# A change to a kernel

A Trainium2 kernel in raw Bass. Each change is traced through the code before it is run; then its result is given, and at the end why.

## The inputs

From the reference program:

~~~python
D_MODEL = 1024
BATCH = 1
SEQ = 256
DEPTH = 2
HEAD_DIM = 64
BLOCK = 128
A_Q_HEADS = 8
A_KV_HEADS = 2
A_WINDOW = 128
B_Q_HEADS = 8
B_KV_HEADS = 2
CMP_LEN = 32
CMP_STRIDE = 16
CMP_HIDDEN = 128
SLC_LEN = 64
N_SLC = 16
N_LOCAL_SLC = 2
B_WINDOW = 512
D_FF = 2816
CONV_WIDTH = 3
ROPE_THETA = 10000.0
EPS = 1e-6
TINY = 1e-30
A_WIDTH = A_Q_HEADS * HEAD_DIM
A_KV_WIDTH = A_KV_HEADS * HEAD_DIM
B_WIDTH = B_Q_HEADS * HEAD_DIM
B_KV_WIDTH = B_KV_HEADS * HEAD_DIM
N_NSA_GATES = 3 * B_Q_HEADS
IN_SIZES = (A_WIDTH, A_KV_WIDTH, A_KV_WIDTH,
            B_WIDTH, B_KV_WIDTH, B_KV_WIDTH, B_KV_WIDTH, B_KV_WIDTH, B_KV_WIDTH, B_KV_WIDTH,
            N_NSA_GATES, D_MODEL, D_MODEL)
IN_COLS = sum(IN_SIZES)
MIX_WIDTH = D_MODEL
ATTN_HEADS = 8
ATTN_HEAD_DIM = 64
ATTN_DIM = ATTN_HEADS * ATTN_HEAD_DIM
CONV_DIM = D_MODEL // 4
POOL_WINDOWS = (2, 4, 8, 16)
N_POOL_GROUPS = len(POOL_WINDOWS)
POOL_DIM = D_MODEL // 4
POOL_GD = POOL_DIM // N_POOL_GROUPS
Q_BLOCK = 128
def setup_inputs(seed=0):
    out = dict(first_inputs(seed))
    for name, value in second_inputs(seed + 1).items():
        if name != "x":
            out[name + "_2"] = value
    return out
def setup_inputs(seed=0):
    import zlib
    import numpy as np
    out = dict(_drawn_inputs(seed))
    spreads = {}
    factors = {'cmp_b1': 4.194, 'ffn_conv_b': 3.927, 'pool_scale_2': 4.378}
    for name, (base, spread) in spreads.items():
        noise = np.random.default_rng([zlib.crc32(name.encode()), seed]).standard_normal(out[name].shape)
        drawn = base * np.exp(spread * noise) if base else spread * noise
        out[name] = __import__('jax').numpy.asarray(drawn.astype(out[name].dtype))
    for name, factor in factors.items():
        out[name] = (out[name] * factor).astype(out[name].dtype)
    return out
~~~

## The kernel

This version passes the check below. Parts that the changes do not touch are left out, as marked.

~~~python
from contextlib import ExitStack
import numpy as np
import concourse.bass as bass
from concourse import mybir
F32 = mybir.dt.float32
F32R = mybir.dt.float32r
I32 = mybir.dt.int32
ALU = mybir.AluOpType
ACT = mybir.ActivationFunctionType
AX_X = mybir.AxisListType.X
ds = bass.ds
P = 128
S = 256
# ... lines 14 to 26 left out
RING, RAW = 4, 3
# ... lines 28 to 69 left out
EARLY = 4
BRANCH = [("mix", 0), ("gate", 4), ("mix", 1), ("gate", 5), ("mix", 2), ("gate", 6), ("gate", 7), ("mix", 3)]
SKEW = 4
RINGP = 5
class Plan:
# ... lines 75 to 96 left out
    def token_major(self, groups, skew):
        n, c0, base = len(groups), self.chunks, self.passes
        def done(i, th):
            return base + i + 1 + (skew if th and i >= n - skew else 0)
        for i, (_, ks) in enumerate(groups):
            self.size.append(len(ks) * HALF)
            self.loads.append((1, 1))
            self.free.append(("pass", done(i, 1)))
        self.chunks += n
        self.passes += n + skew
        return dict(c=c0, groups=groups, skew=skew, late=n - skew < n // 2, half=(done(n // 2 - 1, 0), done(n // 2 - 1, 1)),
                    last=(done(n - 1, 0), done(n - 1, 1)))
# ... lines 109 to 115 left out
    def first_block(self):
# ... lines 117 to 120 left out
        p["early"], p["cmp"] = [], []
        for j in range(EARLY):
            p["early"].append(self.wide(2))
            if j < 2:
                p["cmp"].append(self.wide(1))
        p["branch"] = [(kind, x, *self.wide(4 if kind == "mix" else 2)) for kind, x in BRANCH]
        p["mix_tile"] = [t for kind, _, _, t in p["branch"] if kind == "mix"]
# ... lines 128 to 139 left out
PLAN = Plan()
# ... lines 141 to 149 left out
MAPS = [(u, 0) for u in range(6)] + [(u, b) for u in range(6) for b in (1, 2)]
LAST_MAP = list(range(6)) + [7 + 2 * u for u in range(6)]
def build(nc, a, out):
# ... lines 153 to 238 left out
    bank = [ctx.enter_context(nc.psum_tensor(f"bank{n}", [P, 512], F32)) for n in range(8)]
# ... lines 240 to 252 left out
    act_seq, dve_seq, pool_seq = sem("act_seq"), sem("dve_seq"), sem("pool_seq")
# ... lines 254 to 266 left out
    cmp_z, cmp_x, cmp_e, cmp_p = sem("cmp_z"), sem("cmp_x"), sem("cmp_e"), sem("cmp_p")
    cmp_t, cmp_t_out = sem("cmp_t"), sem("cmp_t_out")
    scores_ready, nmax_ready, exp_ready, inv_ready = sem("scores_ready"), sem("nmax_ready"), sem("exp_ready"), sem("inv_ready")
    probs_ready, pt_ready, pt_out, pv_done = sem("probs_ready"), sem("pt_ready"), sem("pt_out"), sem("pv_done")
# ... lines 271 to 278 left out
    sc_ready, pool_in, pool_sum = sem("sc_ready"), sem("pool_in"), sem("pool_sum")
# ... lines 280 to 282 left out
    def slot_free(eng, c):
        if c >= RING:
            kind, n = PLAN.free[c - RING]
            eng.wait_ge({"sum": sum_ready, "pass": pass_done, "value": value_done}[kind], n)
# ... lines 287 to 320 left out
    PLACED = {p["early"][3][1] + m: 2 + m for p in PLAN.one for m in range(2)}
# ... lines 322 to 325 left out
        return bank[EXTRA[t] if t in EXTRA else PLACED.get(t, t % 4)]
    def gate_place(j):
        if j == 3:
            return tm[:, :, :]
        return SGE[:, 2 * j:2 * j + 2, :] if j < EARLY else SG[:, 2 * (j % 2):2 * (j % 2) + 2, :]
# ... lines 331 to 351 left out
    def _(sp):
# ... lines 353 to 372 left out
        def panel(c, w_, c0):
            v = w_[:, c0:c0 + 256].rearrange("(k p) n -> p k n", p=P)
# ... lines 375 to 383 left out
        def gate(L, j, c):
# ... lines 385 to 394 left out
        for L, p in enumerate(PLAN.one):
            n = 2 * L
            for s, (c, _) in enumerate(p["in"]):
# ... lines 398 to 402 left out
                elif s == 6:
# ... lines 404 to 418 left out
            for j in range(EARLY):
                gate(L, j, p["early"][j][0])
# ... lines 421 to 425 left out
            for kind, x, c, _ in p["branch"]:
                if kind == "gate":
                    gate(L, x, c)
# ... lines 429 to 438 left out
        for L, p in enumerate(PLAN.two):
            n = 2 * DEPTH + 3 * L
            def ffn(f, n_):
                for j, (c, _) in enumerate(p["up"][f]):
                    two(c, [a[nm][L, f, :, j * P:j * P + P] for nm in ("ffn_w_gate_2", "ffn_w_up_2")])
                    if j == 6:
                        gains(n_)
# ... lines 446 to 463 left out
    def _(act):
# ... lines 465 to 472 left out
        def split_to(c, part=1):
            while cut[0] < min(2 * c + part + 1, 2 * PLAN.chunks):
                c_, part_ = cut[0] // 2, cut[0] % 2
                cut[0] += 1
                if part_ == 0:
                    act.wait_ge(landed[c_ % RAW], PLAN.landed(c_))
                    slot_free(act, c_)
                elif PLAN.loads[c_][1]:
                    act.wait_ge(rest_landed[c_ % RAW], PLAN.landed(c_, 1))
                x, y = parts(c_)[part_]
                f(whi[c_ % RING][:, x:y], raw[:, c_ % RAW, x:y], ACT.Copy).then_inc(whi_ready, 1)
# ... lines 484 to 534 left out
                else:
                    f(hsA[:, 4 * dh:4 * dh + 4, th * P:th * P + P], hT, ACT.Copy).then_inc(hi_ready, 1)
        def token_major(n, tiles):
            stage = STAGES[n - 1]
            steps = len(stage["groups"])
            for i in range(steps - stage["skew"] + 1):
                split_to(stage["c"] + i + 3)
                if i == min(steps // 2, steps - stage["skew"]):
                    act.preload_act_table_set("natural_log_exp_and_others")
                    act.wait_ge(tile_out, tiles)
                    first_square(n, 0)
                    if not stage["late"]:
                        first_square(n, 1)
            return stage["c"] + steps - stage["skew"] + 4
        act.dma_start(gain0[:, :], a["attn_pre_gain"][0:1, :]).then_inc(g2_in, 16)
        act.preload_act_table_set("natural_log_exp_and_others")
        for th in range(2):
            act.wait_ge(x_in[th], 16)
            for dh in range(2):
                square(X[:, th, half(dh)], th, 4 + dh)
            rsqrt(0, th, 1, 1.0)
            if th == 0:
                split_to(0, 0)
                high(0, 0)
                split_to(0)
        split_to(1)
        high(0, 1)
        split_to(2)
        for t in range(2):
            low_copy(t)
        act.wait_ge(angles_ready, 1)
        f(sinT[:, :], ang[:, 3, :], ACT.Sin)
        f(cosT[:, :], ang[:, 3, :], ACT.Sin, scale=0.5).then_inc(tables_ready, 1)
# ... lines 568 to 574 stand in the diff
                    n = c - 7
                    act.wait_ge(cmp_in, 2 * L + n + 1)
                    f(RH[:, n, :, 0:30], PB[:, n, 0:480].rearrange("p (k c) -> p k c", c=30), ACT.Copy).then_inc(cmp_hi, 1)
                if c in (10, 12):
                    t = p["cmp"][c // 2 - 5][1]
                    act.wait_ge(sum_ready, t + 1)
                    f(low[0:4 * N_CMP, t % 4, 0:P], tile_bank(t)[0:4 * N_CMP, P:2 * P], ACT.Copy).then_inc(low_ready, 1)
                elif c == 8:
                    act.wait_ge(value_done, 2 * L + 2)
                    for b in range(2):
                        f(V1[:, :, b, :], bank[4 + b][:, 0:3 * P].rearrange("p (n k) -> p n k", k=P), ACT.Copy).then_inc(value_out, 1)
                    for b in range(2):
                        f(gates[:, b, :], bank[4 + b][:, 3 * P:VCOLS], ACT.Sigmoid).then_inc(gates_ready, 1)
                    low_copy(t0 + 12)
                elif c not in (6, 7):
                    t = p["early"][(c - 9) // 2][1] if c > 8 else t0 + 2 * c
                    if t:
                        low_copy(t)
                        low_copy(t + 1)
                if early:
                    split_to(c0 + c + 3)
                if c == 4:
                    act.wait_ge(params_ready, 1)
                    for h in range(2):
                        ins = f(w2cur[:, h, :], w2all[:, L, 0, :], ACT.Copy)
                    ins.then_inc(cur_ready, 1)
                for n, (t, place) in enumerate(KEYS):
                    if rope_step(t) == c:
                        act.wait_ge(rope_done, 11 * L + ROPE.index(t) + 1)
                        f(KSW[HD:P, n, :], U1[0:HD, place, :], ACT.Copy)
                        f(KSW[0:HD, n, :], U1[HD:P, place, :], ACT.Copy).then_inc(kswap_done, 1)
                if c in (10, 12):
                    split_to(c0 + c + 3)
# ... lines 608 to 610 left out
                    if n == 0:
                        f(HC[:, :], x, ACT.Gelu_apprx_tanh, bias=b1).then_inc(cmp_hid, 1)
                    else:
                        f(HCV[:, :, 0:N_CMP].rearrange("p (g r) c -> p g r c", g=2),
                          x.rearrange("p (g c) -> p g c", g=2).unsqueeze(2).broadcast_to([P, 2, 4, N_CMP]),
                          ACT.Gelu_apprx_tanh, bias=b1).then_inc(cmp_hid, 1)
            third, fourth = p["early"][2][1], p["early"][3][1]
            low_copy(third)
            act.preload_act_table_set("natural_log_exp_and_others")
            low_copy(third + 1)
            act.wait_ge(cmp_kv, L + 1)
            act.wait_ge(rope_done, 11 * L + len(ROPE))
            for e in range(2):
                r = slice(HD * e, HD * e + HD)
                ins = f(KC[r, :, N_CMP * e:N_CMP * e + N_CMP], bank[6][r, 0:30].rearrange("p (g c) -> p g c", g=2), ACT.Copy)
            ins.then_inc(cmp_kv_out, 1)
            split_to(p["early"][3][0] + 2)
            done = len(MAPS) * L
            for i in range(len(MAPS) + SKEW + 3):
                m = i - SKEW - 2
                if m == len(MAPS) - 1:
                    low_copy(p["fill"])
                if m in LAST_MAP:
                    o = LAST_MAP.index(m)
                    act.wait_ge(pv_done, done + m + 1)
                    dst, src = o_places(o)
                    f(dst(0), src, ACT.Copy).then_inc(o_hi, 1)
                m = i - SKEW
                if m == len(MAPS) + 1:
                    low_copy(p["fill"] + 1)
                    split_to(p["early"][3][0] + 3)
                if 0 <= m < len(MAPS):
                    act.wait_ge(pt_ready, done + m + 1)
# ... lines 644 to 650 stand in the diff
                    u, br = MAPS[i]
                    nh = len(UNITS[u][2])
                    keys = 512 // nh
                    s_ = st[:, i % RINGP]
                    act.wait_ge(nmax_ready, done + i + 1)
                    if br == 0:
                        f(s_[:, 2, 0:nh], s_[:, 2, 0:nh], ACT.Exp)
                    for x in range(nh):
                        p_ = PB[:, i % RINGP, x * keys:(x + 1) * keys]
                        ins = f(p_, p_, ACT.Exp, bias=s_[:, 0, x:x + 1], scale=-1.0, accum_out=s_[:, 1, x:x + 1])
# ... lines 661 to 667 stand in the diff
                    split_to(p["early"][3][0] + 3, 0)
            def sigmoids(j):
                g_ = gate_place(j)
                for n in range(2):
                    f(g_[:, n, :], g_[:, n, :], ACT.Sigmoid).then_inc(sg_ready, 1)
            for j in range(EARLY):
                if 0 < j < 3:
                    low_copy(p["fill"] + 1 + j)
                if j == 0:
                    act.wait_ge(tile_out, fourth + 2)
                sigmoids(j)
            def mixed_hi(x):
                for m in range(2):
                    j = 2 * x + m
# ... lines 682 to 691 stand in the diff
                        split_to(c + 3)
                if n_ < 2:
                    split_to(c + 3)
                if kind == "gate":
                    act.wait_ge(tile_out, t + 2)
                    sigmoids(x)
                if kind == "gate" and x == 6:
                    mixed_hi(2)
            mixed_hi(3)
            nxt = token_major(n0 + 1, p["up"][0][1])
            norm(n0 + 1, nxt)
            act.preload_act_table_set("gelu_apprx_tanh_and_others")
            for j, (c, t) in enumerate(p["up"]):
                s = j % 2
                for n in range(2):
                    low_copy(t + n)
                    split_to(c + 3, n)
                    if n == 0 and j:
                        act.wait_ge(conv_ready, 44 * L + 2 * j)
                        y = CB[:, 1 - s, 0, :]
                        f(y, y, ACT.Gelu_apprx_tanh).then_inc(act_ready, 1)
                for n in range(2):
                    act.wait_ge(tile_out, t + n + 1)
                    if j >= 2:
                        act.wait_ge(hid_ready, KF * L + j - 1)
                    k = L * 44 + j + 22 * n
                    f(CB[:, s, n, :], UB[:, s, n, 2:S + 2], ACT.Identity,
                      scale=convT[:, 2, k:k + 1], bias=convT[:, 3, k:k + 1]).then_inc(c0_ready, 1)
            split_to(p["up"][-1][0] + 4)
            act.wait_ge(conv_ready, 44 * L + 2 * KF)
            f(CB[:, 1, 0, :], CB[:, 1, 0, :], ACT.Gelu_apprx_tanh).then_inc(act_ready, 1)
            nxt = token_major(n0 + 2, p["up"][-1][1] + 2)
            norm(n0 + 2, nxt)
        for L, p in enumerate(PLAN.two):
            n0 = 2 * DEPTH + 3 * L
            def ffn(k, n_):
                hid0 = KF * (DEPTH + 2 * L + k)
                act.preload_act_table_set("silu_and_others")
                for j, (c, t) in enumerate(p["up"][k]):
                    for n in range(2):
                        low_copy(t + n)
                    split_to(c + 3, 0)
                    act.wait_ge(tile_out, t + 1)
                    if j >= 2:
                        act.wait_ge(hid_ready, hid0 + j - 1)
                    f(CB[:, j % 2, 0, :], UB[:, j % 2, 0, 2:S + 2], ACT.Silu).then_inc(act_ready, 1)
                    split_to(c + 3, 1)
                nxt = token_major(n_, p["up"][k][-1][1] + 2)
                norm(n_, nxt)
            ffn(0, n0 + 1)
            if L == 0:
                f(identR[:, :], ident, ACT.Copy)
                for x in range(2):
                    ins = f(stickR[:, x, :], C("stick"), ACT.Copy)
                ins.then_inc(stick_in, 1)
            def logs(h):
                s_ = SP[:, h % 4, :]
                act.wait_ge(min_ready, 8 * L + h + 1)
                seq.link(f(s_, s_, ACT.Exp))
                f(s_, s_, ACT.Ln, bias=col[:, 1:2]).then_inc(ln_ready, 1)
            def sticks(h):
                act.wait_ge(cum_ready, 8 * L + h + 1)
                f(AB[:, h % 4, :], z_bank(h)[:, 0:384], ACT.Exp).then_inc(ab_ready, 1)
            def heads_hi(s):
                act.wait_ge(stick_pv, 4 * L + s + 1)
                f(hsA[:, s, 0:S], bank[6 + s % 2][:, 0:S], ACT.Copy).then_inc(stick_hi, 1)
            for n, (c, t) in enumerate(p["in"]):
# ... lines 759 to 765 stand in the diff
                        logs(2 * k)
                    low_copy(t + k, scale=SCALE if n < 2 else 1.0)
# ... lines 768 to 773 stand in the diff
                        f(V2[:, b, :], bank[6 + b][:, :], ACT.Copy).then_inc(value_out, 1)
            for h in range(3, 8):
                logs(h)
                sticks(h - 2)
                if h == 5:
                    heads_hi(0)
            heads_hi(1)
            for h in (6, 7):
                sticks(h)
            for s in (2, 3):
                heads_hi(s)
            nxt = token_major(n0 + 2, p["up"][1][0][1])
            norm(n0 + 2, nxt)
            ffn(1, n0 + 3)
    @block.vector
    def _(dve):
        seq = Seq(dve, dve_seq)
        v = nc.vector
        cut = [0]
        def split_to(c, part=1):
            while cut[0] < min(2 * c + part + 1, 2 * PLAN.chunks):
                c_, part_ = cut[0] // 2, cut[0] % 2
                cut[0] += 1
                dve.wait_ge(whi_ready, cut[0])
                x, y = parts(c_)[part_]
                v.tensor_tensor(wlo[c_ % RING][:, x:y], raw[:, c_ % RAW, x:y], whi[c_ % RING][:, x:y].bitcast(F32), ALU.subtract)\
                    .then_inc(wlo_ready, 1)
        def tile_sum(t, dst, n=S, scale=1.0):
            b = t % 4
            dve.wait_ge(low_ready, t + 1)
            if scale == 1.0:
                v.tensor_tensor(dst, tile_bank(t)[:, 0:n], low[:, b, 0:n], ALU.add).then_inc(tile_out, 1)
            else:
                v.scalar_tensor_tensor(dst, tile_bank(t)[:, 0:n], scale, low[:, b, 0:n], ALU.mult, ALU.add).then_inc(tile_out, 1)
# ... lines 808 to 906 left out
            v.tensor_copy(vecT[:, :], bank[5][:, 0:20])
            for k in range(3):
                v.tensor_copy(convT[:, k, :], bank[5][:, (1 + k) * P:(1 + k) * P + 88])
            v.tensor_copy(convT[:, 3, :], bank[4][:, S:S + 88])
            seq.link(v.tensor_copy(posT[:, :], bank[4][:, S + P:S + 2 * P]))
            dve.wait_ge(params_in, 16 * N_PARAMS)
            v.tensor_scalar(nsink[:, :, :], sink[:, :, :], -1.0, None, ALU.mult).then_inc(params_ready, 1)
            dve.wait_ge(params_ready, 1)
        for L, p in enumerate(PLAN.one):
            n0, t0, c0 = 2 * L, p["in"][0][1], p["in"][0][0]
            def rope(r):
                t = ROPE[r]
                dst = U1[:, PLACE[t], :] if t < 6 or t > 9 else QR[:, t - 6, :]
                dve.wait_ge(swap_ready, 11 * L + r + 1)
                v.tensor_tensor(tm[:, r % 2, :], bank[6 + r % 2][:, 0:S], sinT[:, :], ALU.mult).then_inc(swap_used, 1)
                dve.wait_ge(swap_used, 11 * L + r + 1)
                dve.wait_ge(cosmul_ready, 11 * L + r + 1)
                v.tensor_tensor(dst, cq[:, r % 2, :], tm[:, r % 2, :], ALU.add).then_inc(rope_done, 1)
            def cmp_build(n):
                dve.wait_ge(tile_out, t0 + 10 + n + 1)
                dst = PB[:, n, 0:480].rearrange("p (k g c) -> p k g c", g=2, c=N_CMP)
                pos = posT[:, L * 64 + n * 32:L * 64 + n * 32 + 32].rearrange("p (k e) -> p k e", e=2)
                for g in range(2):
                    src = U1[HD * g:HD * g + HD, KCB + n, :].rearrange("p (c l) -> p l c", l=16)
                    for par in range(2):
                        for h in range(2):
                            ins = v.tensor_tensor(
                                dst[HD * par:HD * par + HD, 8 * h:8 * h + 8, g, :],
                                src[:, par:16:2, h:h + N_CMP],
                                pos[HD * g:HD * g + HD, 8 * h:8 * h + 8, par:par + 1].broadcast_to([HD, 8, N_CMP]), ALU.add)
                ins.then_inc(cmp_in, 1)
            def cmp_lo(n):
                dve.wait_ge(cmp_hi, 2 * L + n + 1)
# ... lines 940 to 946 stand in the diff
                    cmp_lo(c - 7)
                if c < 6 or c == 8:
# ... lines 949 to 954 stand in the diff
                        tile_sum(p["early"][j][1] + n, gate_place(j)[:, n, :])
                elif c > 8:
                    n, t = c // 2 - 5, p["cmp"][c // 2 - 5][1]
                    dve.wait_ge(low_ready, t + 1)
                    dve.wait_ge(cmp_clear, 2 * L + 2)
                    r = slice(0, 4 * N_CMP)
                    v.tensor_tensor(HE[r, n, :], tile_bank(t)[r, 0:P], low[r, t % 4, 0:P], ALU.add).then_inc(tile_out, 1)
                    split_to(c0 + c + 3)
                if c == 2 and L == 0:
                    parameters()
                for r, t in enumerate(ROPE):
                    if rope_step(t) == c:
                        rope(r)
                if early:
                    split_to(c0 + c + 3)
                if c in (6, 7):
                    cmp_build(c - 6)
            third, fourth = p["early"][2][1], p["early"][3][1]
            tile_sum(third, gate_place(2)[:, 0, :])
            tile_sum(third + 1, gate_place(2)[:, 1, :])
            dve.wait_ge(cmp_kv_out, L + 1)
            dve.wait_ge(rope_done, 11 * L + len(ROPE))
            v.tensor_tensor(VC[:, :, :], bank[6][:, P:P + HD].unsqueeze(1).broadcast_to([P, 8, HD]),
                            C("heads").unsqueeze(2).broadcast_to([P, 8, HD]), ALU.mult).then_inc(cmp_vc, 1)
            rowsP = PC[:, :, :, 0:N_CMP].rearrange("p b h c -> p (b h) c")
            def per_row(k):
                return stc[:, k, :].unsqueeze(2).broadcast_to([P, 16, N_CMP])
            def cmp_scores():
                dve.wait_ge(gates_ready, 2 * L + 2)
                dve.wait_ge(cmp_z, L + 1)
                z = bank[7][:, 0:S].rearrange("p (b h c) -> p b h c", b=2, h=4)
                mask = C("mask_cmp").rearrange("p (b c) -> p b c", b=2)
                for qb in range(2):
# ... lines 988 to 993 left out
                v.tensor_tensor(rowsP, rowsP, per_row(0), ALU.subtract).then_inc(cmp_x, 1)
            gate = gates[:, :, :].rearrange("p b (h n) -> p (b h) n", n=3)
            def cmp_normalize():
# ... lines 997 to 1000 left out
                seq.link(v.tensor_tensor(stc[:, 3, :], stc[:, 2, :], gate[:, :, 0], ALU.mult))
                v.tensor_tensor(rowsP, rowsP, per_row(3), ALU.mult).then_inc(cmp_p, 1)
            done = len(MAPS) * L
            for i in range(len(MAPS) + SKEW + 3):
                if i < len(MAPS):
                    u, br = MAPS[i]
                    g, qb, hs = UNITS[u]
                    nh = len(hs)
                    keys = 512 // nh
                    s_ = st[:, i % RINGP]
                    m_ = C("mask_c" if br else "mask_a")[:, (1 - qb) * P:2 * P]
                    dve.wait_ge(scores_ready, done + i + 1)
                    if i >= RINGP:
                        dve.wait_ge(pt_ready, done + i - RINGP + 1)
                    for x in range(nh):
                        ins = v.tensor_tensor_reduce(PB[:, i % RINGP, x * keys:(x + 1) * keys], score_place(i, x, keys), m_, -SCALE,
                                                     -3 * NEG if br else nsink[:, L, hs[x]:hs[x] + 1], ALU.add, ALU.min, s_[:, 0, x:x + 1])
                    hd = slice(hs[0], hs[0] + nh)
                    if br == 0:
                        seq.link(ins)
                        ins = v.tensor_tensor(s_[:, 2, 0:nh], s_[:, 0, 0:nh], sink[:, L, hd], ALU.add)
                    ins.then_inc(nmax_ready, 1)
                m = i - 1
                if 0 <= m < len(MAPS):
                    u, br = MAPS[m]
                    g, qb, hs = UNITS[u]
                    nh = len(hs)
                    s_ = st[:, m % RINGP]
                    dve.wait_ge(exp_ready, done + m + 1)
                    if br:
                        seq.link(v.tensor_scalar(s_[:, 1, 0:nh], s_[:, 1, 0:nh], TINY, None, ALU.max))
                    else:
                        seq.link(v.tensor_tensor(s_[:, 1, 0:nh], s_[:, 1, 0:nh], s_[:, 2, 0:nh], ALU.add))
                    v.reciprocal(s_[:, 3, 0:nh], s_[:, 1, 0:nh]).then_inc(inv_ready, 1)
                if i < 2:
# ... lines 1036 to 1044 stand in the diff
                    tile_sum(p["fill"], TA[:, 0, :])
                if m in LAST_MAP:
                    o = LAST_MAP.index(m)
                    dve.wait_ge(o_hi, 12 * L + o + 1)
                    dst, src = o_places(o)
                    v.tensor_tensor(dst(1), src, dst(0).bitcast(F32), ALU.subtract).then_inc(o_done, 1)
            def mixed_lo(x):
                for m in range(2):
                    j = 2 * x + m
# ... lines 1054 to 1066 stand in the diff
                        dve.wait_ge(mix_ready, 8 * L + 2 * x)
                    for n, (m, b) in enumerate(mix_order(x)):
                        if x or n:
                            tile_sum(t + n, TA[:, 2 * m + b, :])
                        if n == 1:
                            if x in (1, 2):
                                mixed_lo(x - 1)
                            split_to(c + 3 if x else c + 2)
                    if x == 0:
                        split_to(c + 3)
                if kind == "gate" and x == 6:
                    mixed_lo(2)
            mixed_lo(3)
            nxt = token_major(n0 + 1)
            norm(n0 + 1, nxt)
            dve.wait_ge(ht_ready, h_at(n0 + 1, 1, 1))
            seq.link(v.memset(UB[:, :, :, 0:2], 0.0))
            def conv(j):
                y = CB[:, j % 2]
                for k in (1, 0):
                    for n in range(2):
                        at = L * 44 + j + 22 * n
                        if k:
                            dve.wait_ge(c0_ready, 44 * L + 2 * j + n + 1)
                        else:
                            dve.wait_ge(dve_seq, seq.n - 1 + n)
                        ins = v.scalar_tensor_tensor(y[:, n, :], UB[:, j % 2, n, k:S + k], convT[:, k, at:at + 1], y[:, n, :],
                                                     ALU.mult, ALU.add)
                        if k:
                            ins.then_inc(dve_seq, 1)
                            seq.n += 1
                        else:
                            ins.then_inc(conv_ready, 1)
            for j, (c, t) in enumerate(p["up"]):
                if j:
                    conv(j - 1)
                for n in range(2):
                    if j >= 2:
                        dve.wait_ge(conv_ready, 44 * L + 2 * j - 2)
                    tile_sum(t + n, UB[:, j % 2, n, 2:S + 2])
                    split_to(c + 3, n)
            conv(KF - 1)
            nxt = token_major(n0 + 2)
            norm(n0 + 2, nxt)
        for L, p in enumerate(PLAN.two):
            n0 = 2 * DEPTH + 3 * L
            def ffn(k, n_):
                hid0 = KF * (DEPTH + 2 * L + k)
                for j, (c, t) in enumerate(p["up"][k]):
                    if j >= 2:
                        dve.wait_ge(hid_ready, hid0 + j - 1)
                    for n in range(2):
                        tile_sum(t + n, UB[:, j % 2, n, 2:S + 2])
                    split_to(c + 3)
                nxt = token_major(n_)
                norm(n_, nxt)
            ffn(0, n0 + 1)
            def clamped(h):
                dve.wait_ge(z_ready, 8 * L + h + 1)
                if h >= 4:
                    dve.wait_ge(cum_ready, 8 * L + h - 3)
                v.tensor_scalar(SP[:, h % 4, :], z_bank(h)[:, 0:384], Z_MAX, None, ALU.min).then_inc(min_ready, 1)
            def softplus(h):
                dve.wait_ge(ln_ready, 8 * L + h + 1)
                v.tensor_tensor(SP[:, h % 4, :], z_bank(h)[:, 0:384], SP[:, h % 4, :], ALU.max).then_inc(sp_ready, 1)
            def heads_lo(s):
                dve.wait_ge(stick_hi, 4 * L + s + 1)
# ... lines 1134 to 1146 stand in the diff
                        clamped(0)
                        clamped(1)
                    if n == 7 and k == 1:
                        softplus(0)
                        clamped(2)
                        clamped(3)
# ... lines 1153 to 1168 stand in the diff
            nxt = token_major(n0 + 2)
            norm(n0 + 2, nxt)
            ffn(1, n0 + 3)
    @block.gpsimd
    def _(pool):
        seq = Seq(pool, pool_seq)
        g_ = nc.gpsimd
        def product(hid0, j, other, t=None):
            if hid0 + j:
                pool.wait_ge(hid_ready, hid0 + j)
            pool.wait_ge(act_ready, hid0 + j + 1)
            if t is not None:
                pool.wait_ge(tile_out, t + 2)
            x, y = CB[:, j % 2, 0, :], other
            dst = hid[:, j, :]
            g_.tensor_tensor(HB[:, j % 2, :], x, y, ALU.mult)
            seq.link(g_.tensor_tensor(dst[:, 0:S], x, y, ALU.mult))
            g_.tensor_tensor(dst[:, S:2 * S], HB[:, j % 2, :], dst[:, 0:S].bitcast(F32), ALU.subtract).then_inc(hid_ready, 1)
        def pin(dst, src, s_):
            pool.dma_start(dst, src).then_inc(s_, 16)
        pool.wait_ge(cleared, 3)
        pool.wait_ge(rest_landed[1], 16)
        pin(rows[B1:B1 + 4, 0, :], a["cmp_b1"].rearrange("l t p -> (l t) p"), rows_in)
        pin(rows[PSC:PSC + 4, 0, :], a["pool_scale_2"].rearrange("l (j p) -> (l j) p", p=P), rows_in)
        pin(rows[CV2:CV2 + 12, 0, :], a["conv_w_2"].rearrange("l k (j p) -> (l k j) p", p=P), rows_in)
        for l in range(DEPTH):
            pin(rows[44 * l:44 * l + 44, 1:4, :], a["ffn_conv_w"][l].rearrange("k (j p) -> j k p", p=P), rows_in)
            pin(rows[44 * l:44 * l + 44, 4, :], a["ffn_conv_b"][l].rearrange("(j p) -> j p", p=P), rows_in)
        for h in range(2):
            pin(rows[:, 5, HD * h:HD * h + HD], a["cmp_pos_emb"].rearrange("l t c d -> (l t c) d"), rows_in)
        pin(w2all[:, :, :, :], a["cmp_w2"].rearrange("l t p d -> p l t d"), params_in)
        for l in range(DEPTH):
            pin(sink[:, l, :], a["attn_sinks"][l:l + 1, :].broadcast_to([P, 8]), params_in)
# ... lines 1202 to 1207 left out
        for L, p in enumerate(PLAN.one):
# ... lines 1209 to 1219 left out
            gate = gates[:, :, :].rearrange("p b (h n) -> p (b h) n", n=3)
            pool.wait_ge(gates_ready, 2 * L + 2)
            for m, (u, br) in enumerate(MAPS):
# ... lines 1223 to 1226 left out
                for x in range(nh):
                    p_ = PB[:, m % RINGP, x * keys:(x + 1) * keys]
                    at = 8 * qb + hs[0] + x
                    ins = g_.tensor_scalar(p_, p_, st[:, m % RINGP, 3, x:x + 1], gate[:, at:at + 1, br] if br else 1.0,
# ... lines 1231 to 1245 left out
        for L, p in enumerate(PLAN.two):
# ... lines 1247 to 1291 left out
    def _(pe):
# ... lines 1293 to 1387 left out
        def token_major(n, src, waits=None, insert=None, lead=None):
            stage = STAGES[n - 1]
            groups, skew, c0 = stage["groups"], stage["skew"], stage["c"]
            steps, k_first, k_end = len(groups), groups[0][1][0], groups[-1][1][-1]
            def products(i, th, ks=None):
                dh, mine = groups[i]
                s = (c0 + i) % RING
# ... lines 1395 to 1405 left out
            for i in range(steps - skew):
                chunk_here(c0 + i)
# ... lines 1408 to 1413 left out
            for i in range(steps - skew, steps):
                chunk_here(c0 + i)
# ... lines 1416 to 1432 left out
        for L, p in enumerate(PLAN.one):
# ... lines 1434 to 1457 left out
            def early_tile(j, m, beside=None):
                c, t = p["early"][j]
# ... lines 1460 to 1462 left out
            for c in range(10):
                if c == 0:
                    enter(n0, p["in"][:first], in_panel)
                elif c in (6, 7):
# ... lines 1467 to 1470 left out
                elif c == 8:
                    chunk_here(p["in"][6][0])
                    tile(t0 + 12, p["in"][6][0], [(k * P, hsA[:, k, :]) for k in range(KD)])
                elif c == 9:
                    for m in range(2):
                        early_tile(0, m, compress(0)(m))
                elif c >= first:
# ... lines 1478 to 1509 left out
            third, fourth = p["early"][2][1], p["early"][3][1]
# ... lines 1511 to 1516 left out
                                 start=True, stop=True, **g32)
                ins.then_inc(cmp_z, 1)
            pe.wait_ge(rope_done, 11 * L + len(ROPE))
            pe.wait_ge(kswap_done, 3 * L + 3)
            done = len(MAPS) * L
            def mixed_tile(c, t, m, b):
                chunk_here(c)
                tile(t, c, [((4 * b + k) * 256 + m * P, hsB[:, 4 * b + k, :]) for k in range(4)])
            for i in range(len(MAPS) + SKEW + 1):
                if i < len(MAPS):
                    u, br = MAPS[i]
                    g, qb, hs = UNITS[u]
                    keys = 512 // len(hs)
                    if i == 0:
                        pe.wait_ge(gates_ready, 2 * L + 2)
                    if i == 1:
                        pe.wait_ge(tile_out, third + 2)
                    if i >= 2:
                        pe.wait_ge(nmax_ready, done + i - 1)
                    for x, h in enumerate(hs):
                        r = HD * (h % 2)
                        q_ = (QR if br else U1)[r:r + HD, h // 2, qb * P:qb * P + P]
                        k_ = (U1[r:r + HD, (KA, KS, KW)[br], 0:keys] if h % 2 == g else KSW[r:r + HD, br, 0:keys])
                        ins = mm(score_place(i, x, keys), q_, k_, start=True, stop=True, **g32)
                    ins.then_inc(scores_ready, 1)
                if i in (1, 3):
                    early_tile(3, i // 2)
                if i == 2:
                    cmp_scores()
                m = i - SKEW
                if 0 <= m < len(MAPS):
                    nh = len(UNITS[MAPS[m][0]][2])
                    nk = 4 // nh
                    pe.wait_ge(probs_ready, done + m + 1)
# ... lines 1551 to 1556 stand in the diff
                    for kb in range(nk):
                        for x in range(nh):
# ... lines 1559 to 1566 stand in the diff
                m = i - SKEW - 1
                if 0 <= m < len(MAPS):
                    u, br = MAPS[m]
                    g, qb, hs = UNITS[u]
                    nh = len(hs)
                    n = nh * P
                    o = m if br == 0 else 6 + u
                    pe.wait_ge(pt_out, done + m + 1)
                    if m < 2:
                        pe.wait_ge(tile_out, fourth + 2)
                    if br < 2 and o >= 2:
                        pe.wait_ge(o_done, 12 * L + o - 1)
                    def every_other(ap, e):
                        return ap.rearrange("k (j e q) -> k j e q", e=2, q=P)[:, :, e, :]
                    if br == 1:
                        for x, h in enumerate(hs):
                            j, r = x // 2 * P, HD * (x % 2)
                            mm(bank[2 + o % 2][r:r + HD, j:j + P], VC[:, h, :], PCT[:, qb * P:qb * P + P],
                               start=j == 0, stop=False, **g32)
                    for kb in range(qb + 1):
                        for e in range(2):
                            ins = mm(bank[2 + o % 2][HD * e:HD * e + HD, 0:n // 2], V1[:, br, kb, HD * g:HD * g + HD],
                                     every_other(PT[:, m % 2, kb * n:kb * n + n], e),
                                     start=br == 0 and kb == 0, stop=br != 1 and kb == qb, **g32)
                    ins.then_inc(pv_done, 1)
                m = i - len(MAPS) - SKEW + 1
                if m >= 0:
                    if m == 0:
                        pe.wait_ge(nmax_ready, done + len(MAPS))
                        pe.wait_ge(o_done, 12 * L + 6)
                    mixed_tile(p["branch"][0][2], p["fill"] + m, m, 0)
            pe.wait_ge(o_done, 12 * L + 12)
            for kind, x, c, t in p["branch"]:
                if kind == "gate":
# ... lines 1601 to 1610 left out
        for L, p in enumerate(PLAN.two):
            n0 = 2 * DEPTH + 3 * L
            def ffn(k, n_):
                enter(n_ - 1, p["up"][k][:3], in_pair)
                for ct in p["up"][k][3:]:
                    two_tiles(ct, in_pair)
                token_major(n_, hid, lambda k_: (hid_ready, KF * (DEPTH + 2 * L + k) + k_ + 1), 2)
            ffn(0, n0 + 1)
            done = 8 * L
            def logits(s):
# ... lines 1621 to 1626 left out
                if s == 3:
                    pe.wait_ge(ab_ready, done + 3)
# ... lines 1629 to 1635 left out
            def sums(h):
                b_, s_ = z_bank(h), SP[:, h % 4, :]
                pe.wait_ge(sp_ready, done + h + 1)
                mm(b_[:, 0:S + P], C("ntri"), s_, start=False, stop=False, **g32)
                mm(b_[:, P:S], nones[:, :], s_[:, S:S + P], start=False, stop=True, **g32).then_inc(cum_ready, 1)
            def values(s):
                b_ = bank[6 + s % 2]
                pe.wait_ge(ab_ready, done + 2 * s + 2)
# ... lines 1644 to 1655 left out
            for n, ct in enumerate(p["in"]):
                if n == 0:
                    enter(n0 + 1, p["in"][:3], in_panel)
                elif n == 7:
# ... lines 1660 to 1669 left out
                elif n > 2:
# ... lines 1671 to 1675 left out
            for n in range(2):
                pe.wait_ge(pool_in, 2 * L + n + 1)
                mm(pooled_place(n), poolw[:, L, n, :], U2[:, 18 + n, :], start=True, stop=True, **g32).then_inc(pool_sum, 1)
# ... lines 1679 to 1705 left out
def kernel(**inputs):
# ... lines 1707 to 1711 left out
    handles = {n: nc.dram_tensor(f"in_{n}", v.shape, mybir.dt.from_np(v.dtype), kind="ExternalInput").ap()
               for n, v in arrays.items()}
    out = nc.dram_tensor("result", (1, S, D), F32, kind="ExternalOutput").ap()
# ... lines 1715 to 1717 left out
~~~

## The check

Each version is built for the chip and then run in the instruction-level simulator with its race detector on. The run must end, and the outputs must be finite and agree with the reference within bounds. A version can fail by a data race, a semaphore race, a deadlock, NaN or inf, wrong values, a read of memory that it has not written, or a refusal by the build. The simulator fills memory that was never written with NaN and refuses most reads of bytes that still belong to an earlier tile.

## Change 1, to the kernel above

~~~diff
--- before.py
+++ after.py
@@ -568,7 +568,7 @@
         for L, p in enumerate(PLAN.one):
             n0, t0, c0 = 2 * L, p["in"][0][1], p["in"][0][0]
             for c in range(13):
-                early = L == 0 and c < 4
+                early = c < 4 if L == 0 else c in (1, 2)
                 if not early and c not in (10, 12):
                     split_to(c0 + c + 3)
                 if c in (7, 8):
@@ -644,7 +644,7 @@
                     if m >= 2:
                         act.wait_ge(pv_done, done + m - 1)
                     f(PT[:, m % 2, :], bank[6 + m % 2][:, :], ACT.Copy).then_inc(pt_out, 1)
-                if m == 0:
+                if m == 2:
                     act.wait_ge(cmp_t, L + 1)
                     f(PCT, bank[7][:, 0:S], ACT.Copy).then_inc(cmp_t_out, 1)
                 if i < len(MAPS):
@@ -661,7 +661,7 @@
                     ins.then_inc(exp_ready, 1)
                 if i in (1, 3):
                     low_copy(fourth + i // 2)
-                if i == 2:
+                if i == 3:
                     act.wait_ge(cmp_x, L + 1)
                     f(PC[:, :, :, 0:N_CMP], PC[:, :, :, 0:N_CMP], ACT.Exp, scale=SCALE).then_inc(cmp_e, 1)
                 if m == len(MAPS) - 1:
@@ -682,10 +682,12 @@
                     act.wait_ge(mix_ready, 8 * L + j + 1)
                     f(MS[:, j, 0:S], MX[:, m, :], ACT.Copy).then_inc(mix_hi, 1)
             for n_, (kind, x, c, t) in enumerate(p["branch"]):
-                if kind == "gate" and n_ != 1:
+                if kind == "gate" and x > EARLY + 1:
                     split_to(c + 3)
                 for n in range(2 if kind == "gate" else 4 if n_ else 0):
                     low_copy(t + n)
+                    if kind == "gate" and x == EARLY + 1 and n == 0:
+                        split_to(c + 3)
                     if kind == "mix" and n == 1:
                         if x in (1, 2):
                             mixed_hi(x - 1)
@@ -759,7 +761,7 @@
                 if n == 4:
                     split_to(c + 1)
                     split_to(c + 2)
-                if n < 7:
+                if n < 7 and n != 1:
                     split_to(c + 3)
                 for k in range(2):
                     if n == 7:
@@ -768,6 +770,8 @@
                     if n == 7 and k == 0:
                         logs(1)
                         sticks(0)
+                if n == 1:
+                    split_to(c + 3)
                 if n == 4:
                     act.wait_ge(value_done, 2 * DEPTH + 2 * L + 2)
                     for b in range(2):
@@ -940,7 +944,7 @@
                 v.tensor_tensor(RH[:, n, :, 30:60], PB[:, n, 0:480].rearrange("p (k c) -> p k c", c=30),
                                 RH[:, n, :, 0:30].bitcast(F32), ALU.subtract).then_inc(cmp_rhs, 1)
             for c in range(13):
-                early = c < 4 if L == 0 else c == 0
+                early = c < 4 if L == 0 else c < 3
                 if not early and c not in (10, 12):
                     split_to(c0 + c + 3)
                 if c in (7, 8):
@@ -949,6 +953,8 @@
                     for t in (2 * c, 2 * c + 1) if c < 6 else (12,):
                         if t0 + t >= 2:
                             tile_sum(t0 + t, U1[:, PLACE[t], :])
+                    if L and c == 1:
+                        split_to(c0 + c + 3)
                 elif c in (9, 11):
                     j = (c - 9) // 2
                     for n in range(2):
@@ -1036,9 +1042,9 @@
                     split_to(p["early"][3][0] + 2, i)
                 if i in (2, 4):
                     tile_sum(fourth + i // 2 - 1, gate_place(3)[:, i // 2 - 1, :])
-                if i == 2:
+                if i == 3:
                     cmp_scores()
-                if i == 3:
+                if i == 4:
                     cmp_normalize()
                 m = i - SKEW - 2
                 if m == len(MAPS) - 1:
@@ -1054,13 +1060,15 @@
                     dve.wait_ge(mix_hi, 8 * L + j + 1)
                     v.tensor_tensor(MS[:, j, S:2 * S], MX[:, m, :], MS[:, j, 0:S].bitcast(F32), ALU.subtract).then_inc(mix_split, 1)
             for n_, (kind, x, c, t) in enumerate(p["branch"]):
-                if kind == "gate" and n_ > 1:
+                if kind == "gate" and x > EARLY + 1:
                     split_to(c + 3, 0)
                 if kind == "gate":
                     if x >= EARLY + 2:
                         dve.wait_ge(mix_ready, 8 * L + x - 1)
                     for n in range(2):
                         tile_sum(t + n, gate_place(x)[:, n, :])
+                        if x == EARLY + 1 and n == 0:
+                            split_to(c + 3, 0)
                     split_to(c + 3)
                 else:
                     if x:
@@ -1134,13 +1142,13 @@
                 v.tensor_tensor(hsA[:, s, S:2 * S], bank[6 + s % 2][:, 0:S], hsA[:, s, 0:S].bitcast(F32), ALU.subtract)\
                     .then_inc(stick_done, 1)
             def pooled(n):
-                dve.wait_ge(pool_sum, 2 * L + n + 1)
+                dve.wait_ge(pool_sum, 2 * L + 2)
                 k = PSC + 2 * L + n
                 seq.link(v.tensor_scalar(hsA[:, 6 + n, 0:S], pooled_place(n), vecT[:, k:k + 1], 1.0, ALU.mult, ALU.mult))
                 v.scalar_tensor_tensor(hsA[:, 6 + n, S:2 * S], pooled_place(n), vecT[:, k:k + 1],
                                        hsA[:, 6 + n, 0:S].bitcast(F32), ALU.mult, ALU.subtract).then_inc(side_done, 1)
             for n, (c, t) in enumerate(p["in"]):
-                if n < 7:
+                if n < 7 and n != 1:
                     split_to(c + 3)
                 for k in range(2):
                     if n == 7 and k == 0:
@@ -1153,16 +1161,18 @@
                         softplus(1)
                         softplus(2)
                     tile_sum(t + k, U2[:, 2 * PANELS[n] + k, :], scale=SCALE if n < 2 else 1.0)
+                if n == 1:
+                    split_to(c + 3)
             for h in range(3, 8):
                 softplus(h)
                 if h == 3:
+                    pooled(0)
                     clamped(4)
                     clamped(5)
-                    pooled(0)
-                if h in (4, 5):
-                    clamped(h + 2)
+                    pooled(1)
                 if h == 5:
-                    pooled(1)
+                    clamped(6)
+                    clamped(7)
                     heads_lo(0)
             for s in range(1, 4):
                 heads_lo(s)
@@ -1551,6 +1561,8 @@
                     if m == 0:
                         pe.wait_ge(cmp_vc, L + 1)
                     elif m == 1:
+                        pe.wait_ge(cmp_x, L + 1)
+                    elif m == 3:
                         pe.wait_ge(cmp_t_out, L + 1)
                     else:
                         pe.wait_ge(pt_out, done + m - 1)
@@ -1559,8 +1571,9 @@
                             ins = nc.tensor.transpose(bank[6 + m % 2][:, (kb * nh + x) * P:(kb * nh + x + 1) * P],
                                                       PB[:, m % RINGP, (x * nk + kb) * P:(x * nk + kb + 1) * P], ident)
                     ins.then_inc(pt_ready, 1)
-                if m == 0:
+                if m == 2:
                     pe.wait_ge(cmp_p, L + 1)
+                    pe.wait_ge(pt_out, done + 2)
                     for qb in range(2):
                         ins = nc.tensor.transpose(bank[7][:, qb * P:qb * P + P], PC[:, qb, :, :].rearrange("p h c -> p (h c)"), ident)
                     ins.then_inc(cmp_t, 1)
~~~

### Trace

1. Hunks in order.
 - ACT `early`: for L=1, c in (1,2) now splits after the low copies (`whi`, `whi_ready`).
 - ACT `PCT` copy: from m==0 to m==2 (bank 7, `cmp_t`, `cmp_t_out`).
 - ACT exp on `PC`: from i==2 to i==3 (`cmp_x`, `cmp_e`).
 - ACT branch loop: gate 5 splits after its first low copy; gates 6 and 7 still split before.
 - ACT second block: panel n==1 splits after its low copies.
 - DVE `early`: c<3 for L=1, with an explicit split at c==1 after the tile sums.
 - DVE `cmp_scores` from i=2 to 3 and `cmp_normalize` from 3 to 4.
 - DVE branch: the matching gate 5 move.
 - DVE `pooled` waits for `pool_sum` 2L+2. Both calls move to h==3; `clamped(6)` and `clamped(7)` go to h==5. Panel n==1 splits late.
 - PE: m==1 waits `cmp_x`, m==3 waits `cmp_t_out`, and m==2 falls to `pt_out`. The `PC` transposes move to m==2 with an added `pt_out` wait.

2. Bank 7 is the contested place. Its order on PE is z at i==2, map 1's transposes at i=5, map 2's transposes into bank 6 and `PC`'s into bank 7 at i=6, then map 3 into bank 7 at i=7. Can map 1 overwrite z before DVE reads it? `cmp_x` is incremented by `v.tensor_tensor(rowsP, rowsP, per_row(0), ALU.subtract)`, which comes after the z reads on the same queue. The Trainium skill's PSUM page states that VectorE's queue is strict FIFO and that engine-attached updates fire on completion. The subtract uses what those reads produced, and `pe.wait_ge(cmp_x, L + 1)` closes it.

3. Can the `PC` transposes overwrite map 1's data while ACT copies it? `pe.wait_ge(pt_out, done + 2)` counts the copies of m=0 and m=1, so bank 7 is free. For bank 6, m==2 takes the else branch with `done + 1`, the copy of m=0. For m==3 the `pt_out` wait is gone, but PE already waited for done+2 at m==2, and `cmp_t_out` covers ACT's read of `PC`'s transposes. At m==4 the wait is done+3 and at m==5 it is done+4. All bank 6 and 7 reuses are ordered.

4. Map 0 writes bank 6 at i=4 behind `cmp_vc`, which follows DVE's read of `bank[6]`; this is unaltered. The first reader of `PCT` is PV with br==1: MAPS[6] is the first, at i=11, four trips after PE waited `cmp_t_out` at i=7. The new write of `PCT` at ACT i=6 precedes it. `PCT`'s own placement is in left-out lines, so an alias cannot be tested.

5. Does the shift close a cycle?
 - DVE i=3 waits scores 4, exp 3 and `cmp_z`. PE issues `cmp_scores` at i==2, and scores i=3 only needs nmax done+2.
 - ACT i=3 waits nmax done+4, which DVE gives early in its i=3. It then does `low_copy(fourth + 1)`, produced by PE's i==3 early tile, and then waits `cmp_x`, produced at the end of DVE i=3.
 - DVE i=4 waits exp done+4, given before ACT's `low_copy` and `cmp_x`. It sums fourth+1, then needs `cmp_e` from ACT i=3.
 - PE i=4 needs nmax done+3 and the probabilities of map 0. PE i=5 waits `cmp_x`, already given at DVE i=3, and `tile_out` fourth+2, given at DVE i=4.
 - PE i=6 needs `cmp_p` from DVE i=4, and `pt_out` done+2 from ACT i=5. ACT's copy at i=5 comes before the exp of i=5 and needs only `pt_ready` done+2 from PE i=5.
 - ACT i=6 copies map 2 after `pv_done` done+1, from PE i=5, then waits `cmp_t` from PE i=6. PE's PV of m=1 in the same trip needs only done+2. PE i=7 waits `cmp_t_out`.
 Every edge points backwards.

6. The ring of `PB` has 5 slots: DVE i=5 waits `pt_ready` done+1, given by PE i=4 after `cmp_vc`. DVE i=6 needs done+2 from PE i=5, whose `cmp_x` was incremented at DVE i=3. DVE i=7 needs done+3, incremented by map 2's transposes before PE waits for `cmp_p`. Nothing later of DVE is needed. The last trips are unaltered in count: `cmp_t`, `cmp_p`, `cmp_x` and `cmp_e` still rise once per layer.

7. Splits for L=1. With c=1, ACT does `low_copy` of tiles 2 and 3, then chunk c0+4; DVE sums tiles 2 and 3, then subtracts chunk c0+4. Could PE need chunk 4 to make tiles 2 and 3? Those tiles use chunk 1, and chunk 3 was split at c=0. Slot reuse needs chunk 0's completion, already past once tile 3 exists, apart from any interleaving in `enter` (left out). With c=2, DVE runs ropes before the subtract of chunk 5; L=0 holds the same order at that c under `early = c < 4`. ACT splits before its `rope_done` waits. The cursor `cut` keeps `whi_ready` and `wlo_ready` in chunk order. At c=3 both engines split first again.

8. Gate 5 is at n_=3, with chunk c. ACT: low t, split c+3 in both parts, low t+1. DVE: sum t, subtract part 0, sum t+1, then part 1. DVE's wait for low t+1 comes after ACT has finished both parts. The slot of chunk c+3 is that of c-1, mix 1, whose tiles PE ended before tile t. No cycle. Gates 6 and 7 have x>5, and gate 4 still reaches `if n_ < 2`; no chunk is skipped.

9. Panel n==1 of the second block: ACT low copies of chunk 1, then split 4; DVE two sums, then subtract 4. Chunk 3 was split at n==0, so PE can proceed past the entry. Closed.

10. `pooled`: PE issues both pool matmuls consecutively, each after its `pool_in`, following the panel loop. DVE at h==3 waits for both. The only thing between the first and second increment is `pool_in` 2L+2, fed by GpSimd (lines left out). Does the earlier write of `hsA[:, 6 + n]` overtake PE's reads as the panels' activations? Those tiles precede the pool matmuls on PE, whose matmuls complete in order, so the wait covers them. The stronger wait also keeps DVE's read of slot 0 from meeting PE's write of slot 1, should they share a bank.

11. Stick order: `clamped(6)` now follows `softplus(5)`. ACT's `logs(6)` comes after `logs(5)`, `sticks(3)` and `heads_hi(0)`. `softplus(5)` needs `ln_ready` 6 from `logs(5)`, which needs `clamped(5)` at h==3. `clamped(7)` waits `z_ready` 8 and `cum_ready` 4; logits(3) wait `ab_ready` done+3 from ACT's `sticks(2)`, and `cum_ready` 4 needs `softplus(3)`. Neither needs `clamped(6)`. `min_ready` keeps the order 4, 5, 6, 7, and the `SP` slot waits travel inside `clamped`. PE's exact sequence in lines 1679 to 1705 is left out.

12. No new operand form or allocation appears. The riskiest new access is the `PC` transposes into bank 7 after map 1; `pe.wait_ge(pt_out, done + 2)` closes it, with `cmp_x` before and `cmp_t_out` after. No printed line leads to a fault, so the version is expected to pass; the residue is in unseen aliases and PE order.

Verdict before the run: it passes the check (chance of passing: 88 in 100).

### Result

The version passed the check. It also gave the right result on a Trainium2 chip.

## Why change 1 passed

A near version failed with a data race:

~~~text
PsumBankConflict: PSUM bank conflict (core 0): DVE READ(bank7) and the earlier PE WRITE(bank7) both use PSUM bank 7, partitions 0-31, and nothing orders them: the earlier instruction is PE instruction #5580 and engine DVE is only synchronized with PE instructions through #5579.
Prior Instruction I-16577 :  PE Matmult wait:S[pool_in]>=2 out=[dt.float32@bank7_set+256:[[512, 128], [1, 256]]] in=[dt.float32@U2_100_set+4864:[[5120, 128], [1, 256]], dt.float32@poolw_74_set+128:[[512, 128], [1, 128]]] start_tensor_calc=True stop_tensor_calc=True tile_size=(128, 128) tile_position=(0, 0)  update:S[pool_sum]++1
[cut]
~~~

From that version to this one:

~~~diff
--- before.py
+++ after.py
@@ -1143,5 +1143,5 @@
                     .then_inc(stick_done, 1)
             def pooled(n):
-                dve.wait_ge(pool_sum, 2 * L + n + 1)
+                dve.wait_ge(pool_sum, 2 * L + 2)
                 k = PSC + 2 * L + n
                 seq.link(v.tensor_scalar(hsA[:, 6 + n, 0:S], pooled_place(n), vecT[:, k:k + 1], 1.0, ALU.mult, ALU.mult))
~~~

The case turns on bank 7 in the second block. PE issues the two pool matmuls back to back: `mm(pooled_place(n), ...).then_inc(pool_sum, 1)`. Change 1 lets DVE call `pooled(0)` right after `softplus(3)`, ahead of `clamped(4)` and `clamped(5)`. A wait of `2 * L + n + 1` releases it after the first matmul only.

The near version had that wait. Its message shows DVE reading bank 7 while synchronized only through PE #5579. PE #5580, the matmul waiting `pool_in` >= 2 and writing `bank7_set+256`, is unordered with that read. The single differing line, `dve.wait_ge(pool_sum, 2 * L + 2)`, makes DVE wait for both matmuls.

The rule comes from the message, and the Trainium skill's PSUM page agrees: a TensorE write and a VectorE access to one bank and quadrant collide even at different columns.

In the kernel before the change the weaker wait passed. `pooled(0)` stood after `clamped(4)` and `clamped(5)`, which wait `z_ready` 8L+5 and 8L+6 and `cum_ready` 8L+1 and 8L+2. Likely PE raises some of these only after the pool matmuls; its order there is left out.

The first-block move also holds: `cmp_x`, `pt_out` done+2 and `cmp_t_out` order bank 7 between z, the maps and the `PC` transposes.

The trace in hindsight. The forecast was right. Step 10 decided it: it saw that the stronger wait keeps DVE's read of slot 0 from PE's write of slot 1, "should they share a bank"; the message shows that they do. It did not name the lost cover of `clamped(4)` and `clamped(5)`. Step 1 is inexact: `pooled(0)` already stood at h==3 and only moved ahead of `clamped(4)` and `clamped(5)`, and `clamped(7)` already stood at h==5. Steps 4, 7, 10 and 11 rested on left-out lines: the place of `PCT`, `enter`, the activations of the panels with the `pool_in` source, and PE's stick order. The passing run settles these for the simulator; the chip gave the right result too.

To carry over. When a read of PSUM is moved ahead of other waits on its engine, check whether those waits had also ordered it against another engine's later write to different columns of the same bank; if they had, let its own semaphore count cover that write, as here, or order the two in another way.
